# A change to a kernel

A Trainium2 kernel in Tile. Each change is traced through the code before it is run; then its result is given, and at the end why.

## The inputs

From the reference program:

~~~python
D_MODEL = 1024
BATCH = 1
SEQ = 512
DEPTH = 2
CHUNK = 64
N_MIXERS = 2
N_LAYERS_A = (DEPTH + 1) // 2
N_LAYERS_B = DEPTH // 2
A_HEADS = 8
A_HEAD_DIM = 64
A_V_DIM = 2 * A_HEAD_DIM
Q_BLOCK = 128
T5_BUCKETS = 32
T5_MAX_DIST = 1024
B_HEADS = 16
B_HEAD_DIM = D_MODEL // B_HEADS
LEFT_CHUNKS = 8
BAND = (LEFT_CHUNKS + 1) * CHUNK
MAX_REL = 256
N_EXPERTS = 16
N_GROUPS = 4
E_PER_GROUP = N_EXPERTS // N_GROUPS
TOPK_GROUPS = 1
TOP_K = 2
D_FF_EXPERT = 512
NORM_EPS = 1e-6
NEG_INF = -1e30
kernel_name = "hybrid_diffattn_chunkattn_grouped_moe"
_drawn_inputs = setup_inputs
def setup_inputs(seed: int = 0) -> dict:
    key = jax.random.key(seed)
    ks = jax.random.split(key, 24)
    D, F, E = D_MODEL, D_FF_EXPERT, N_EXPERTS
    nrm = lambda k, shape, s: jax.random.normal(k, shape, jnp.float32) * s
    gain = lambda k, shape: 1.0 + 0.02 * jax.random.normal(k, shape, jnp.float32)
    return {
        "x": nrm(ks[0], (BATCH, SEQ, D), 1.0),
        "c": nrm(ks[1], (BATCH, D), 1.0),
        "ada_w": nrm(ks[2], (DEPTH, D, 6 * D), 0.5 * D ** -0.5),
        "ada_b": nrm(ks[3], (DEPTH, 6 * D), 0.01),
        "norm_mix_g": gain(ks[4], (DEPTH, D)),
        "norm_ffn_g": gain(ks[5], (DEPTH, D)),
        "t5_bias": nrm(ks[6], (T5_BUCKETS, A_HEADS), 0.2),
        "a_w_qkv": nrm(ks[7], (N_LAYERS_A, D, 3 * D), D ** -0.5),
        "a_q_gain": gain(ks[8], (N_LAYERS_A, A_HEAD_DIM)),
        "a_k_gain": gain(ks[9], (N_LAYERS_A, A_HEAD_DIM)),
        "a_lambda": nrm(ks[10], (N_LAYERS_A, 4, A_HEAD_DIM), 0.1),
        "a_subln_g": gain(ks[11], (N_LAYERS_A, A_V_DIM)),
        "a_w_o": nrm(ks[12], (N_LAYERS_A, D, D), D ** -0.5),
        "b_w_qkv": nrm(ks[13], (N_LAYERS_B, D, 3 * D), D ** -0.5),
        "b_q_gain": gain(ks[14], (N_LAYERS_B, B_HEAD_DIM)),
        "b_k_gain": gain(ks[15], (N_LAYERS_B, B_HEAD_DIM)),
        "b_rel_bias": nrm(ks[16], (N_LAYERS_B, B_HEADS, 2 * MAX_REL + 1), 0.2),
        "b_w_o": nrm(ks[17], (N_LAYERS_B, D, D), D ** -0.5),
        "router_w": nrm(ks[18], (D, E), D ** -0.5),
        "router_bias": nrm(ks[19], (E,), 0.01),
        "moe_w_gate": nrm(ks[20], (DEPTH, E, D, F), D ** -0.5),
        "moe_w_up": nrm(ks[21], (DEPTH, E, D, F), D ** -0.5),
        "moe_w_down": nrm(ks[22], (DEPTH, E, F, D), F ** -0.5),
    }
def setup_inputs(seed=0):
    import zlib
    import numpy as np
    out = dict(_drawn_inputs(seed))
    spreads = {}
    factors = {'norm_mix_g': 4.612,
     'a_q_gain': 7.605,
     'a_k_gain': 5.93,
     'a_subln_g': 3.519,
     'b_q_gain': 8.0,
     'b_k_gain': 8.0,
     'b_rel_bias': 4.97}
    for name, (base, spread) in spreads.items():
        noise = np.random.default_rng([zlib.crc32(name.encode()), seed]).standard_normal(out[name].shape)
        drawn = base * np.exp(spread * noise) if base else spread * noise
        out[name] = __import__('jax').numpy.asarray(drawn.astype(out[name].dtype))
    for name, factor in factors.items():
        out[name] = (out[name] * factor).astype(out[name].dtype)
    return out
~~~

## The kernel

This version passes the check below. Parts that the changes do not touch are left out, as marked.

~~~python
import math
from contextlib import ExitStack
import numpy as np
import concourse.bass as bass
import concourse.tile as tile
from concourse import mybir
from concourse._compat import with_exitstack
F32 = mybir.dt.float32
F32R = mybir.dt.float32r
BF = mybir.dt.bfloat16
F16 = mybir.dt.float16
I32 = mybir.dt.int32
AF = mybir.ActivationFunctionType
OP = mybir.AluOpType
AX = mybir.AxisListType
PSUM = bass.MemoryType.PSUM
DRAM = bass.MemoryType.DRAM
D = 1024
S = 512
NT = S // 128
NE = 16
FF = 512
EPS = 1e-6
# ... lines 24 to 26 left out
class Ring:
    def __init__(self, nc, pool, tag, bufs):
        self.nc, self.pool, self.tag, self.bufs = nc, pool, tag, bufs
        self.todo, self.ready, self.live = [], [], []
    def add(self, items):
        self.todo.extend(items)
        self.pump()
# ... lines 34 to 40 left out
    def take(self):
        return self.ready.pop(0)
    def done(self, t):
        for v in self.live:
            if v[0] is t:
                v[1] = True
        while self.live and self.live[0][1]:
            self.live.pop(0)
        self.pump()
def run_streams(streams):
    live = [[g, float(tot), 0.0] for g, tot in streams]
# ... lines 52 to 66 left out
):
    nc = tc.nc
    V, A, P, G = nc.vector, nc.scalar, nc.tensor, nc.gpsimd
    ctx.enter_context(tc.manual_schedule())
    const = ctx.enter_context(tc.tile_pool(name="const", bufs=1))
    small = ctx.enter_context(tc.tile_pool(name="small", bufs=3))
    dram = ctx.enter_context(tc.tile_pool(name="dram", bufs=1, space=DRAM))
    ringp = ctx.enter_context(tc.tile_pool(name="ring", bufs=1))
    psum = ctx.enter_context(tc.tile_pool(name="psum", bufs=1, space=PSUM))
    def bank(tag, bufs):
        return psum.tile([128, 512], F32, tag=tag, name=tag, bufs=bufs)
    def bc_row(ap, off, n):
        return bass.AP(tensor=ap.tensor, offset=ap.offset + off, ap=[[0, 128], [1, n]])
    def col(ap, off, p, n=1):
        return bass.AP(tensor=ap.tensor, offset=ap.offset + off, ap=[[n, p], [1, n]])
    def flip(b):
        v = b.rearrange("p (t i) -> p t i", i=128)
        return bass.AP(tensor=v.tensor, offset=v.offset + 127, ap=[list(v.ap[0]), list(v.ap[1]), [-1, 128]])
    bg = []
    def bg_step(n=1):
# ... lines 87 to 96 stand in the diff
            lambda: V.tensor_scalar(i, m.bitcast(I32), 1, None, op0=OP.logical_shift_right),
            lambda: V.tensor_scalar(y.bitcast(I32), i, -1, 0x5F3759DF, op0=OP.mult, op1=OP.add)]
        ops += 3 * [
            lambda: V.tensor_mul(t, y, m),
            lambda: V.scalar_tensor_tensor(t, t, -0.5, y, op0=OP.mult, op1=OP.mult),
            lambda: V.scalar_tensor_tensor(y, t, 1.5, y, op0=OP.add, op1=OP.mult)]
        if later:
            bg.extend(ops)
        else:
            for o in ops:
                o()
        return y
    xs = const.tile([128, NT, D], F32)
# ... lines 110 to 114 left out
    R_A = 3
    ring = Ring(nc, ringp, "ring", R_A)
    def ada_item(l, g, j):
        return bass.AP(tensor=ada_w.tensor, offset=ada_w.offset + (l * D + j) * 6 * D + g * 2048,
                       ap=[[8 * 6 * D, 128], [2048, 1], [1, 2048]])
    def qkv_item(w, blk, q):
        return bass.AP(tensor=w.tensor, offset=w.offset + blk * D + q * 256,
                       ap=[[8 * 3 * D, 128], [3 * D, 8], [1, 256]])
    def wo_item(w, q):
        return bass.AP(tensor=w.tensor, offset=w.offset + q * 256 * D,
                       ap=[[D, 128], [128 * D, 2], [1, D]])
    BLOCKS = []
    for q in range(4):
        BLOCKS += [("qkv", 0, q), ("qkv", 1, q), ("qkv", 2, q)]
        if q == 2:
            BLOCKS.append(("wo", 0, 0))
# ... lines 131 to 137 stand in the diff
            return qkv_item(a_w_qkv if l == 0 else b_w_qkv, i, q)
        return wo_item(a_w_o if l == 0 else b_w_o, q)
    items = [ada_item(0, 0, j) for j in range(8)] + [w_item(0, BLOCKS[0])]
    al = list(ada_list)
    for n in range(len(BLOCKS)):
        if n + 1 < len(BLOCKS):
            items.append(w_item(0, BLOCKS[n + 1]))
        for _ in range(ada_after[n]):
            items.append(ada_item(*al.pop(0)))
    ring.add(items)
    jp = const.tile([128, 128], I32)
    G.iota(jp, pattern=[[1, 128]], base=0, channel_multiplier=-1)
    ident = const.tile([128, 128], F32)
    V.tensor_scalar(ident, jp, 0.0, None, op0=OP.is_equal)
    before = const.tile([128, 128], F16)
    V.tensor_scalar(before, jp, 0.0, None, op0=OP.is_gt)
    ones_b = const.tile([128, 128], F16)
    V.memset(ones_b, 1.0)
    ones_f = const.tile([128, 1], F32)
    V.memset(ones_f, 1.0)
    slot1 = const.tile([128, 128], F16)
    G.iota(slot1, pattern=[[1, 128]], base=1, channel_multiplier=0,
           allow_small_or_imprecise_dtypes=True)
# ... lines 161 to 165 left out
    G.iota(tokid, pattern=[[128, NT], [0, NE]], base=-int(OOB), channel_multiplier=1,
           allow_small_or_imprecise_dtypes=True)
# ... lines 168 to 172 left out
    G.dma_start(rws, bass.AP(tensor=router_w.tensor, offset=router_w.offset,
                             ap=[[8 * NE, 128], [NE, 8], [1, NE]]))
# ... lines 175 to 177 left out
    gmix = const.tile([128, 2, 8], F32)
    gffn = const.tile([128, 2, 8], F32)
# ... lines 180 to 204 left out
    csil = const.tile([128, 8], F32)
    cth = const.tile([128, 8], F32)
    A.activation(cth, ccol, AF.Exp, scale=-1.0)
    V.tensor_scalar(cth, cth, 1.0, None, op0=OP.add)
    V.reciprocal(cth, cth)
    V.tensor_mul(csil, ccol, cth)
    modd = dram.tile([2, 6 * D], F32, name="modd")
# ... lines 212 to 214 left out
    with rset as rp:
# ... lines 216 to 218 left out
        G.dma_start(oh, t5_onehot)
        ra = rp.tile([8, RELW], F32)
        for o, n in ((0, 512), (512, 128)):
            b = bank("o", 1)
            P.matmul(b[0:8, :n], t5s, oh[:, o:o + n], start=True, stop=True)
            V.tensor_copy(ra[:, o:o + n], b[0:8, :n])
        G.dma_start(rowsA, ra)
        rbt = rp.tile([16, RELW], F32)
        G.dma_start(rbt[:, 256:RELW], bass.AP(tensor=b_rel_bias.tensor, offset=b_rel_bias.offset,
                                              ap=[[513, 16], [1, RELW - 256]]))
# ... lines 229 to 283 stand in the diff
        hT_hi = htp.tile([128, 8, S], F32R, name="hT_hi")
        hT_lo = htp.tile([128, 8, S], F32R, name="hT_lo")
        ssq = small.tile([128, NT], F32, tag="ssq", name="ssq")
        xn = []
        for t in range(NT):
            b = att.tile([128, D], F32, tag="big", name="big", bufs=4)
            A.activation(b, xs[:, t, :], AF.Square, accum_out=ssq[:, t:t + 1])
            xn.append(b)
        rs = rsqrt(NT, ssq, 1.0 / D, EPS)
        for t in range(NT):
            V.tensor_scalar(xn[t], xs[:, t, :], rs[:, t:t + 1], None, op0=OP.mult)
        if l == 0:
            for j in range(8):
# ... lines 297 to 328 stand in the diff
        def load_T(p):
            if p > 7:
                return
            n = 1 if l == 0 else 2
            rows = rowsA if l == 0 else rowsB
            for i in range(n):
                t = att.tile([128, 512], F32, tag="T", name="T", bufs=4)
                G.dma_start(t, bass.AP(tensor=rows.tensor, offset=rows.offset + (n * p + i) * RELW + 1,
# ... lines 337 to 391 stand in the diff
            while side:
                side.pop(0)()
            while pe_bg and kind == "wo":
                pe_bg.pop(0)()
            state["cur"] = nxt
# ... lines 397 to 416 stand in the diff
            bg_step(len(bg))
            i, q, raw = state.pop("post")
            t_ = att.tile([128, 2, S], F32, tag="qT" if i == 0 else "kT", name="qkT", bufs=2)
            for pr in range(2):
                b = bank("tr", 2)
                for t in range(NT):
                    P.transpose(b[:, 128 * t:128 * t + 128], raw[:, t, 128 * pr:128 * pr + 128], ident)
                if i == 0:
                    A.activation(t_[:, pr, :].rearrange("p (t i) -> p t i", i=128), flip(b), AF.Copy,
                                 scale=gain[:, l, :])
# ... lines 427 to 435 left out
        def att_stream(q):
# ... lines 437 to 441 left out
            def scores(pr, qt):
                nk = 128 * (qt + 1)
                st_ = small.tile([128, 6], F32, tag="st", name="st")
                pst, pl = [], []
                for m in range(2):
                    ps = bank("s", 2)
# ... lines 448 to 451 left out
                for m in range(2):
                    T = Tt[2 * q + pr, 0 if l == 0 else m]
                    p = att.tile([128, 512], F32, tag="p", name="p", bufs=4)
                    V.tensor_tensor_reduce(out=p[:, :nk], in0=pst[m][:, :nk], in1=T[:, 512 - nk:],
                                           scale=-1.0, scalar=3e38, op0=OP.add, op1=OP.min,
                                           accum_out=st_[:, m:m + 1])
                    A.activation(p[:, :nk], p[:, :nk], AF.Exp, scale=-1.0, bias=st_[:, m:m + 1],
                                 accum_out=st_[:, 2 + m:3 + m])
# ... lines 460 to 478 left out
            def turn(pr, qt, pl):
                nk = 128 * (qt + 1)
                r = []
                for m, p in enumerate(pl):
                    b = bank("tr", 2)
                    for kt in range(qt + 1):
                        s = slice(128 * kt, 128 * kt + 128)
                        P.transpose(b[:, s], p[:, s], ident)
                    pT = att.tile([128, 512], F32, tag="pT", name="pT", bufs=3)
                    if m == 0:
                        A.activation(pT[:, :nk], b[:, :nk], AF.Copy)
                    else:
                        V.tensor_copy(pT[:, :nk], b[:, :nk])
                    r.append(pT)
                return r
# ... lines 494 to 504 left out
                on = att.tile([128, 4, 128], F32, tag="on", name="on", bufs=2)
# ... lines 506 to 508 left out
                    osq = att.tile([128, 4, 128], F32, tag="hf", name="hf", bufs=2)
# ... lines 510 to 517 left out
            def finish_b(ohi, olo, pr, on):
                bg_step(len(bg))
                b = bank("tr", 2)
                for t in range(NT):
                    P.transpose(b[:, 128 * t:128 * t + 128], on[:, t, :], ident)
                oh_ = ohi[:, pr, :].rearrange("p (t i) -> p t i", i=128)
                A.activation(oh_, flip(b), AF.Copy)
                V.tensor_sub(olo[:, pr, :].rearrange("p (t i) -> p t i", i=128), flip(b), oh_.bitcast(F32))
            state["finish_b"] = finish_b
            steps = [(pr, qt) for pr in range(2) for qt in range(NT)]
# ... lines 528 to 541 stand in the diff
                    if wait == 0:
                        finish_b(*fin)
                        fin = None
                if prev and prev[1] == NT - 1:
                    fin, wait = (ohi, olo, prev[0], finish_a(prev[0])), 2
                prev = (pr, qt, weigh(*sc_)) if pr < 2 else None
# ... lines 548 to 566 stand in the diff
                state["finish_b"](*state.pop("fin"))
            if n == 3:
                hst.close()
                before_tail()
        return st, main_stream([idx["wo", 0, 3]])
    def weights_items(l):
        def gu(w, e, h):
            return bass.AP(tensor=w.tensor, offset=w.offset + (l * NE + e) * D * FF + h * 4 * FF,
                           ap=[[8 * FF, 128], [FF, 4], [1, FF]])
        def dn(e, h):
            return bass.AP(tensor=moe_w_down.tensor,
                           offset=moe_w_down.offset + (l * NE + e) * D * FF + h * 2 * D,
                           ap=[[4 * D, 128], [D, 2], [1, D]])
# ... lines 580 to 588 stand in the diff
        tp = ExitStack()
        trans = None
        hs = dram.tile([S, D], F32, name=f"hs{l}")
        yb = dram.tile([2 * S, D], F32, name=f"yb{l}")
        lgps = {}
        srw = small.tile([128, NE], F32, tag="srw", name="srw", bufs=2)
# ... lines 595 to 612 stand in the diff
                for j in range(8):
                    P.matmul(b[:, 0:NE], mcol[:, l, 2, j:j + 1].to_broadcast([128, 128]), rw[:, j, 0:NE],
                             start=(j == 0), stop=(j == 7))
# ... lines 616 to 647 stand in the diff
        mp = mst.enter_context(tc.tile_pool(name="moe", bufs=1))
# ... lines 649 to 683 stand in the diff
        V.tensor_scalar(sc, sc, 1.0, None, op0=OP.add)
        V.reciprocal(sc, sc)
        sel = rt.tile(E4, F32, name="sel")
        V.tensor_tensor(sel, sc, rb[:, None, :].to_broadcast(E4), op=OP.add)
        s4 = sel.rearrange("p t (g e) -> p (t g) e", e=4)
        def beats(src, n):
            sh = [128, n, 4, 4]
            gt = rt.tile(sh, F32, name=f"gt{n}")
            eq = rt.tile(sh, F32, name=f"eq{n}")
            i0, i1 = src[:, :, None, :].to_broadcast(sh), src[:, :, :, None].to_broadcast(sh)
            rk = rt.tile([128, n, 4], F32, name=f"rk{n}")
# ... lines 695 to 719 left out
        V.tensor_scalar(top, rk, 2.0, None, op0=OP.is_lt)
# ... lines 721 to 754 left out
        HG = 4
        hgs = [mp.tile([128, D], F32, name=f"hg{i}") for i in range(HG)]
        for t in hgs:
            G.memset(t, 0.0)
        def gather(e):
            G.indirect_dma_start(out=hgs[e % HG], out_offset=None, in_=hs,
                                 in_offset=bass.IndirectOffsetOnAxis(ap=idx[:, e, 0:1], axis=0),
                                 bounds_check=S - 1, oob_is_err=False)
        scats = []
        def scatter(e, y):
            s = G.indirect_dma_start(out=yb, out_offset=bass.IndirectOffsetOnAxis(ap=idx[:, e, 1:2], axis=0),
                                     in_=y, in_offset=None, bounds_check=2 * S - 1, oob_is_err=False)
            for o in scats:
                tc.declare_no_dep(s.ins, o.ins, reason="each row is written by one expert")
            scats.append(s)
# ... lines 770 to 777 stand in the diff
        b2 = bank("tr", 2)
        for t in range(NT):
            P.matmul(b2[:, 0:NE], ones_b, Mb[:, t, :], start=(t == 0), stop=(t == NT - 1))
        cmax = rt.tile([128, 1], F32, name="cmax")
# ... lines 782 to 788 stand in the diff
        wt = rt.tile(E4, F32, name="wt")
        def gate_weights():
            for k in range(2):
                V.tensor_mul(wt, sc, ohk[k])
                V.tensor_reduce(w12[:, k, :], wt, axis=AX.X, op=OP.add)
            V.tensor_add(w12[:, 2, :], w12[:, 0, :], w12[:, 1, :])
            V.reciprocal(w12[:, 2, :], w12[:, 2, :])
# ... lines 796 to 823 stand in the diff
            t = pool.tile([128, FF], F32, tag="th", name="th", bufs=2)
            A.activation(t, g, AF.Tanh, scale=0.5)
            V.scalar_tensor_tensor(t, t, 1.0, g, op0=OP.add, op1=OP.mult)
            return t
        def act2(t, u, pool):
            V.scalar_tensor_tensor(t, t, 0.5, u, op0=OP.mult, op1=OP.mult)
            return t
        def evac_y(banks, pool):
            y = pool.tile([128, D], F32, tag="y", name="y", bufs=2)
            for nb in range(2):
# ... lines 834 to 846 stand in the diff
            if e == 0:
                for k in range(4, NE, 4):
# ... lines 849 to 878 stand in the diff
                pe4 = op_.tile([128, NT], F32, name="pe4")
                ax4 = op_.tile([128, NT, 2], F16, name="ax4")
                ps4 = op_.tile([128, NT], F32, name="ps4")
                oho = op_.tile([128, NT, 128], F16, name="oho")
                hgo = op_.tile([128, D], F32, name="hgo")
                ixo = op_.tile([128, 2], I32, name="ixo")
                G.memset(hgo, 0.0)
# ... lines 886 to 897 stand in the diff
                            V.tensor_scalar(oho[:, t, :], slot1, ps4[:, t:t + 1], None, op0=OP.is_equal)
                        b = bank("tr", 2)
                        for t in range(NT):
                            P.matmul(b[:, 0:2], oho[:, t, :], ax4[:, t, :], start=(t == 0), stop=(t == NT - 1))
                        V.tensor_scalar(ixo, b[:, 0:2], OOB, None, op0=OP.add)
                        G.indirect_dma_start(out=hgo, out_offset=None, in_=hs,
                                             in_offset=bass.IndirectOffsetOnAxis(ap=ixo[:, 0:1], axis=0),
# ... lines 905 to 919 stand in the diff
                            in_=evac_y(yo, op_), in_offset=None, bounds_check=2 * S - 1, oob_is_err=False)
        with tc.tile_pool(name="comb", bufs=2, side="right") as cp:
            for t in range(NT):
                for k in range(2):
                    y = cp.tile([128, D], F32, tag=f"yc{k}", name="yc", bufs=NT)
                    nc.sync.dma_start(y, yb[k * S + 128 * t:k * S + 128 * t + 128, :])
                    V.scalar_tensor_tensor(xs[:, t, :], y, w12[:, k, t:t + 1], xs[:, t, :],
                                           op0=OP.mult, op1=OP.add)
                if l == 1:
                    G.dma_start(out.rearrange("b (t p) d -> p (b t) d", p=128)[:, t, :], xs[:, t, :])
        mst.close()
def _t5_onehot():
    rel = np.arange(RELW) - S
    nb, mx = 16, 8
# ... lines 934 to 943 left out
def kernel(**inputs):
# ... lines 945 to 951 left out
    for name in _INS + ["t5_onehot"]:
        a = np.ascontiguousarray(ins[name])
        arrays[f"in_{name}_dram"] = a
        args.append(nc.dram_tensor(f"in_{name}_dram", a.shape, mybir.dt.from_np(a.dtype),
                                   kind="ExternalInput").ap())
    for i, (shape, dtype) in enumerate(_OUTS):
        args.append(nc.dram_tensor(f"out_{i}_dram", shape, mybir.dt.from_np(np.dtype(dtype)),
                                   kind="ExternalOutput").ap())
# ... lines 960 to 963 left out
~~~

## The check

Each version is built for the chip and then run in the instruction-level simulator with its race detector on. The run must end, and the outputs must be finite and agree with the reference within bounds. A version can fail by a data race, a semaphore race, a deadlock, NaN or inf, wrong values, a read of memory that it has not written, or a refusal by the build. The simulator fills memory that was never written with NaN and refuses most reads of bytes that still belong to an earlier tile. Tile gives a tile its slot at its first write; tiles of one tag take their slots in the order in which the code first writes them, while other ready work may be reordered; a deadlock over slots is found when the kernel is built. The race detector takes semaphore waits and drains, with what follows from them, as order. Queue order serves between TensorE's matmuls and transposes, except in the row-tile case below; on another engine it does not order a compute instruction's write after an earlier compute instruction's read, whatever the distance. It also counts as data races, when nothing orders them, two engines on one PSUM bank and 32-partition quadrant, reads included; two matmuls from different row tiles of one tiling mode into one bank and quadrant; and two Pool instructions in which different Q7 cores both read or both write the same 16 partitions, the cores being counted from each operand's start partition. A wait on an engine's compute instruction covers its earlier compute instructions. Most reads of SBUF or PSUM bytes last written under another tensor's name are refused, padding included.

## Change 1, to the kernel above

~~~diff
--- before.py
+++ after.py
@@ -87,10 +87,10 @@
         for _ in range(n):
             if bg:
                 bg.pop(0)()
-    def rsqrt(n, src, scale, eps, later=False):
+    def rsqrt(n, src, scale, eps, later=False, out=None):
         m = small.tile([128, n], F32, tag="rq_m", name="rq_m")
         i = small.tile([128, n], I32, tag="rq_i", name="rq_i")
-        y = small.tile([128, n], F32, tag="rq_y", name="rq_y")
+        y = small.tile([128, n], F32, tag="rq_y", name="rq_y") if out is None else out
         t = small.tile([128, n], F32, tag="rq_t", name="rq_t")
         ops = [
             lambda: V.tensor_scalar(m, src, scale, eps, op0=OP.mult, op1=OP.add),
@@ -131,7 +131,7 @@
     BLOCKS += [("wo", 0, 1), ("wo", 0, 2), ("wo", 0, 3)]
     ADA_SEQ = [(0, 1), (0, 2), (1, 0), (1, 1), (1, 2)]
     ada_list = [(l, g, j) for l, g in ADA_SEQ for j in range(8)]
-    ada_after = [3] * 13 + [1, 0, 0]
+    ada_after = [0, 4, 4] + [3] * 10 + [2, 0, 0]
     def w_item(l, b):
         kind, i, q = b
         if kind == "qkv":
@@ -229,55 +229,57 @@
         V.tensor_copy(rbt[:, 0:256], rbt[:, 256:257].to_broadcast([16, 256]))
         G.dma_start(rowsB, rbt)
     adap = ctx.enter_context(tc.tile_pool(name="adap", bufs=1))
+    wsp = ctx.enter_context(tc.tile_pool(name="wsp", bufs=4))
+    def split_half(raw, k, scale=None):
+        s = slice(1024 * k, 1024 * k + 1024)
+        hi = wsp.tile([128, 1024], F32R, tag="whi", name="whi")
+        lo = wsp.tile([128, 1024], F32R, tag="wlo", name="wlo")
+        if scale is not None:
+            V.tensor_mul(raw[:, s], raw[:, s], scale)
+        A.activation(hi, raw[:, s], AF.Copy)
+        V.tensor_sub(lo, raw[:, s], hi.bitcast(F32))
+        return hi, lo
     mod_ps = {}
     mcol = const.tile([128, 2, 4, 8], F32)
     pe_bg = []
-    def cols(mr, n0, o, g=None):
-        cb = bank("tr", 2)
-        for hf in range(2):
-            n = n0 + hf
-            for j2 in range(8):
-                P.matmul(cb[64 * hf:64 * hf + 64, j2:j2 + 1],
-                         mr[32 * n:32 * n + 1, j2:512:8], ones_f[32 * n:32 * n + 1, :],
-                         start=True, stop=True)
-        if g is None:
-            V.tensor_copy(o, cb[:, 0:8])
-        else:
-            V.scalar_tensor_tensor(o, cb[:, 0:8], 1.0, g, op0=OP.add, op1=OP.mult)
+    def cols(mr, outs):
+        for k in range(2):
+            cb = bank("tr", 2)
+            for j in range(4):
+                P.transpose(cb[0:64, 128 * j:128 * j + 128], mr[:, 4 * k + j:512:8], ident)
+            for n, o, g in outs:
+                for hf in range(2):
+                    V.tensor_copy(o[64 * hf:64 * hf + 64, 4 * k:4 * k + 4], cb[0:64, 32 * (n + hf):512:128])
+        for n, o, g in outs:
+            if g is not None:
+                V.scalar_tensor_tensor(o, o, 1.0, g, op0=OP.add, op1=OP.mult)
     def ada_chunk(l, g, j):
         t = ring.take()
         if j == 0:
             mod_ps[0] = bank("ada", 1)
             ab = adap.tile([128, 512], F32, tag="adab", name="adab", bufs=1)
             for n in range(4):
-                G.dma_start(ab[32 * n:32 * n + 1, :],
+                G.dma_start(ab[32 * n:32 * n + 32, :],
                             bass.AP(tensor=ada_b.tensor,
                                     offset=ada_b.offset + l * 6 * D + g * 2048 + n * 512,
-                                    ap=[[512, 1], [1, 512]]))
+                                    ap=[[0, 32], [1, 512]]))
             mod_ps[1] = ab
         for n in range(4):
-            P.matmul(mod_ps[0][32 * n:32 * n + 1, :], csil[:, j:j + 1], t[:, n * 512:n * 512 + 512],
-                     start=(j == 0), stop=(j == 7))
+            P.matmul(mod_ps[0][32 * n:32 * n + 32, :], csil[:, j:j + 1].to_broadcast([128, 32]),
+                     t[:, n * 512:n * 512 + 512], start=(j == 0), stop=(j == 7))
         ring.done(t)
         if j < 7:
             return
         mr = adap.tile([128, 512], F32, tag="modrow", name="modrow", bufs=1)
-        for n in range(4):
-            V.tensor_add(mr[32 * n:32 * n + 1, :], mod_ps[0][32 * n:32 * n + 1, :],
-                         mod_ps[1][32 * n:32 * n + 1, :])
-            if g:
-                o = g * 2048 + n * 512
-                G.dma_start(modd[l:l + 1, o:o + 512], mr[32 * n:32 * n + 1, :])
-        if g == 0:
-            pe_bg.append(lambda: cols(mr, 0, mcol[:, l, 0, :]))
-            pe_bg.append(lambda: cols(mr, 2, mcol[:, l, 1, :], gmix[:, l, :]))
-        elif g == 1:
-            pe_bg.append(lambda: cols(mr, 2, mcol[:, l, 2, :]))
-        else:
-            pe_bg.append(lambda: cols(mr, 0, mcol[:, l, 3, :], gffn[:, l, :]))
+        V.tensor_add(mr, mod_ps[0], mod_ps[1])
+        for n in ((), (0, 1), (2, 3))[g]:
+            o = g * 2048 + n * 512
+            G.dma_start(modd[l:l + 1, o:o + 512], mr[32 * n:32 * n + 1, :])
+        outs = ([(0, mcol[:, l, 0, :], None), (2, mcol[:, l, 1, :], gmix[:, l, :])],
+                [(2, mcol[:, l, 2, :], None)], [(0, mcol[:, l, 3, :], gffn[:, l, :])])[g]
+        pe_bg.append(lambda: cols(mr, outs))
     def mixer(l, on_x, before_tail):
         st = ExitStack()
-        wsp = st.enter_context(tc.tile_pool(name="wsp", bufs=2))
         att = st.enter_context(tc.tile_pool(name="att", bufs=1))
         hst = ExitStack()
         htp = hst.enter_context(tc.tile_pool(name="htp", bufs=1, side="right"))
@@ -297,32 +299,47 @@
                 ada_chunk(0, 0, j)
             while pe_bg:
                 pe_bg.pop(0)()
+        state = {}
         def load_split(i):
             raw = ring.take()
-            hi = wsp.tile([128, 2048], F32R, tag="whi", name="whi")
-            lo = wsp.tile([128, 2048], F32R, tag="wlo", name="wlo")
+            parts = []
             def piece(k):
-                s = slice(512 * k, 512 * k + 512)
-                if BLOCKS[i][0] == "wo":
-                    V.tensor_mul(raw[:, s], raw[:, s], g1[:, 512 * (k % 2):512 * (k % 2) + 512])
-                A.activation(hi[:, s], raw[:, s], AF.Copy)
-                V.tensor_sub(lo[:, s], raw[:, s], hi[:, s].bitcast(F32))
-                if k == 3:
+                parts.append(split_half(raw, k, state["g1"] if BLOCKS[i][0] == "wo" else None))
+                if k == 1:
                     ring.done(raw)
-            return hi, lo, piece
+            return parts, piece
         cur = load_split(0)
-        for k in range(4):
-            cur[2](k)
+        cur[1](0)
+        cur[1](1)
+        acc = [bank("mm", 2), bank("mm", 2), bank("s", 2), bank("s", 2)]
+        raw0 = att.tile([128, NT, 256], F32, tag="g1", name="raw0", bufs=1)
+        def acc_j(j):
+            wh, wl = cur[0][j // 4]
+            w = slice(256 * (j % 4), 256 * (j % 4) + 256)
+            for t in range(NT):
+                for i, (a, b) in enumerate(((hT_hi, wh), (hT_lo, wh), (hT_hi, wl))):
+                    P.matmul(acc[t][:, :256], a[:, j, 128 * t:128 * t + 128], b[:, w],
+                             start=(j == 0 and i == 0), stop=(j == 7 and i == 2))
         for j in range(8):
             b = bank("tr", 2)
             for t in range(NT):
                 P.transpose(b[:, 128 * t:128 * t + 128], xn[t][:, j:D:8], ident)
             sj, bj = mcol[:, l, 1, j:j + 1], mcol[:, l, 0, j:j + 1]
+            f = att.tile([128, 512], F32, tag="hf", name="hf", bufs=2)
             A.activation(hT_hi[:, j, :], b, AF.Identity, scale=sj, bias=bj)
-            f = att.tile([128, 512], F32, tag="hf", name="hf", bufs=2)
-            V.tensor_scalar(f, b, sj, bj, op0=OP.mult, op1=OP.add)
-            (V if j % 2 else G).tensor_sub(hT_lo[:, j, :], f, hT_hi[:, j, :].bitcast(F32))
-        g1 = att.tile([128, D], F32, name="g1")
+            if j % 2:
+                A.activation(f, b, AF.Identity, scale=sj, bias=bj)
+            else:
+                V.tensor_scalar(f, b, sj, bj, op0=OP.mult, op1=OP.add)
+            V.tensor_sub(hT_lo[:, j, :], f, hT_hi[:, j, :].bitcast(F32))
+            if j:
+                acc_j(j - 1)
+        acc_j(7)
+        for t in range(NT):
+            A.activation(raw0[:, t, :], acc[t][:, :256], AF.Copy)
+        state["cur"] = load_split(1)
+        state["cur"][1](0)
+        state["cur"][1](1)
         qkvT = {}
         Tt = {}
         oT = {}
@@ -337,55 +354,70 @@
                                        ap=[[1, 128], [1, 512]]))
                 G.memset(t[64:128, 448:512], NEG)
                 Tt[p, i] = t
-        state = {"cur": cur}
+        def post_qk(i, q, raw):
+            sq = att.tile([128, NT, 256], F32, tag="big", name="big", bufs=4)
+            A.activation(sq, raw, AF.Square)
+            ss = small.tile([128, 16], F32, tag="ss", name="ss")
+            bg.extend([lambda: None] * 4)
+            bg.append(lambda: V.tensor_reduce(ss, sq.rearrange("p t (h d) -> p (t h) d", d=64),
+                                              axis=AX.X, op=OP.add))
+            r = rsqrt(16, ss, 1.0 / 64, EPS, later=True)
+            v3 = raw.rearrange("p t (h d) -> p (t h) d", d=64)
+            bg.append(lambda: V.tensor_mul(v3, v3, r[:, :, None].to_broadcast([128, 16, 64])))
+            state["post"] = (i, q, raw)
         def main_block(n):
             kind, i, q = BLOCKS[n]
-            hi, lo, _ = state["cur"]
+            parts, _ = state["cur"]
             nxt = load_split(n + 1) if n + 1 < len(BLOCKS) else None
             adas = []
             if l == 0:
                 adas = [ada_list.pop(0) for _ in range(ada_after[n])]
-            side = [lambda k=k: nxt[2](k) for k in range(4)] if nxt else []
+            side = [lambda k=k: nxt[1](k) for k in range(2)] if nxt else []
             side += [lambda a=a: ada_chunk(*a) for a in adas]
+            slots_ = [1, 3, 5, 7, 9, 11] if kind == "qkv" else [1, 3, 4, 5, 6]
+            n_y = 0
+            def tick():
+                nonlocal n_y
+                n_y += 1
+                bg_step(2)
+                if pe_bg and n_y in (3, 5):
+                    pe_bg.pop(0)()
+                if side and n_y >= slots_[-len(side)] and n_y in slots_:
+                    side.pop(0)()
             if kind == "qkv":
                 raw = att.tile([128, NT, 256], F32, tag="v" if i == 2 else "big", name="raw",
                                bufs=2 if i == 2 else 4)
-            n_y = 0
             for t in range(NT):
                 ts_ = slice(128 * t, 128 * t + 128)
                 if kind == "qkv":
                     ps = bank("mm", 2)
                     k = 0
                     for j in range(8):
-                        w = slice(256 * j, 256 * j + 256)
+                        hi, lo = parts[j // 4]
+                        w = slice(256 * (j % 4), 256 * (j % 4) + 256)
                         for a, b in ((hT_hi, hi), (hT_lo, hi), (hT_hi, lo)):
                             P.matmul(ps[:, :256], a[:, j, ts_], b[:, w], start=(k == 0), stop=(k == 23))
                             k += 1
                             if k == 24:
                                 A.activation(raw[:, t, :], ps[:, :256], AF.Copy)
                             if k % 8 == 0:
-                                bg_step(2)
-                                n_y += 1
-                                if pe_bg and n_y in (3, 5):
-                                    pe_bg.pop(0)()
-                                if side and (n_y % 2 or len(side) > 12 - n_y):
-                                    side.pop(0)()
+                                tick()
                                 yield 870.0
                 else:
                     ohi, olo = oT[q]
                     for nb in range(2):
                         ps = bank("mm", 2)
                         k = 0
+                        ns = slice(512 * nb, 512 * nb + 512)
                         for j in range(2):
-                            w = slice(D * j + 512 * nb, D * j + 512 * nb + 512)
+                            hi, lo = parts[j]
                             for a, b in ((ohi, hi), (olo, hi), (ohi, lo)):
-                                P.matmul(ps, a[:, j, ts_], b[:, w], start=(k == 0), stop=(k == 5))
+                                P.matmul(ps, a[:, j, ts_], b[:, ns], start=(k == 0), stop=(k == 5))
                                 k += 1
-                        ns = slice(512 * nb, 512 * nb + 512)
                         V.tensor_add(xs[:, t, ns], xs[:, t, ns], ps)
-                        bg_step(2)
-                        if side:
-                            side.pop(0)()
+                        if q == 3:
+                            bg_step(5)
+                        tick()
                         yield 1300.0
                     if q == 3 and t:
                         on_x(t - 1)
@@ -397,20 +429,10 @@
             if kind == "wo":
                 if q == 3:
                     on_x(NT - 1)
-                return
-            if i == 2:
+            elif i == 2:
                 qkvT[q, 2] = raw
-                return
-            sq = att.tile([128, NT, 256], F32, tag="big", name="big", bufs=4)
-            A.activation(sq, raw, AF.Square)
-            ss = small.tile([128, 16], F32, tag="ss", name="ss")
-            bg.extend([lambda: None] * 4)
-            bg.append(lambda: V.tensor_reduce(ss, sq.rearrange("p t (h d) -> p (t h) d", d=64),
-                                              axis=AX.X, op=OP.add))
-            r = rsqrt(16, ss, 1.0 / 64, EPS, later=True)
-            v3 = raw.rearrange("p t (h d) -> p (t h) d", d=64)
-            bg.append(lambda: V.tensor_mul(v3, v3, r[:, :, None].to_broadcast([128, 16, 64])))
-            state["post"] = (i, q, raw)
+            else:
+                post_qk(i, q, raw)
         def flush_post():
             if "post" not in state:
                 return
@@ -528,14 +550,14 @@
             prev, fin = None, state.pop("fin", None)
             wait = 2
             for pr, qt in steps + [(2, 0)]:
-                if prev:
-                    pT = turn(*prev)
                 if pr < 2:
                     if qt == 0:
                         load_T(2 * q + pr + 1)
                     sc_ = scores(pr, qt)
-                yield 1.0
+                    yield 1.0
                 if prev:
+                    pT = turn(*prev)
+                    yield 1.0
                     values(prev[0], prev[1], pT)
                 if fin:
                     wait -= 1
@@ -548,19 +570,22 @@
                 yield 1.0
             state["fin"] = fin
         def att_cost():
-            return 18.0
+            return 25.5
         idx = {b: n for n, b in enumerate(BLOCKS)}
         groups = []
         for q in range(4):
             groups.append([idx["qkv", i, q] for i in range(3)] + ([idx["wo", 0, 0]] if q == 2 else []))
         groups.append([idx["wo", 0, 1], idx["wo", 0, 2]])
         load_T(0)
+        groups[0] = groups[0][1:]
+        post_qk(0, 0, raw0)
         for n, ns in enumerate(groups):
             streams = [(main_stream(ns), 4 * 2600.0 * len(ns) * (1.25 if n == 4 else 1.0))]
             if 1 <= n <= 4:
                 streams.append((att_stream(n - 1), att_cost()))
             if n == 1:
-                G.dma_start(g1, bc_row(modd, l * 6 * D + 2 * D, D))
+                state["g1"] = att.tile([128, D], F32, tag="g1", name="g1", bufs=1)
+                G.dma_start(state["g1"], bc_row(modd, l * 6 * D + 2 * D, D))
             run_streams(streams)
             flush_post()
             if n == 4:
@@ -580,9 +605,9 @@
         it = []
         for e in range(NE + 1):
             if e < NE:
-                it += [gu(moe_w_gate, e, 0), gu(moe_w_gate, e, 1), gu(moe_w_up, e, 0), gu(moe_w_up, e, 1)]
+                it += [("gu", gu(w, e, h)) for w in (moe_w_gate, moe_w_up) for h in range(2)]
             if e:
-                it += [dn(e - 1, 0), dn(e - 1, 1)]
+                it += [("dn", dn(e - 1, h)) for h in range(2)]
         return it
     R_M = 5
     for l in range(2):
@@ -595,18 +620,12 @@
         rstd = small.tile([128, NT], F32, tag="rstd", name="rstd", bufs=2)
         T = {}
         def before_tail():
-            p = T["p"] = tp.enter_context(tc.tile_pool(name="trans", bufs=1, side="right"))
-            T["a2"] = p.tile([128, D], F32, name="a2")
-            T["s2"] = p.tile([128, D], F32, name="s2")
-            T["gf"] = p.tile([128, D], F32, name="gf")
-            G.dma_start(T["s2"], bc_row(modd, l * 6 * D + 3 * D, D))
-            G.dma_start(T["a2"], bc_row(modd, l * 6 * D + 4 * D, D))
-            G.dma_start(T["gf"], bc_row(norm_ffn_g, l * D, D))
+            T["p"] = tp.enter_context(tc.tile_pool(name="trans", bufs=1, side="right"))
             T["ss"] = small.tile([128, NT], F32, tag="ssx", name="ssx")
         def on_x(t):
             p = T["p"]
+            bg_step(len(bg))
             if t == 0:
-                V.scalar_tensor_tensor(T["a2"], T["a2"], 1.0, T["gf"], op0=OP.add, op1=OP.mult)
                 T["rwa"] = p.tile([128, 8, 32], F32, name="rwa")
                 V.tensor_mul(T["rwa"], rw, mcol[:, l, 3, :, None].to_broadcast([128, 8, 32]))
                 b = bank("tr", 2)
@@ -616,32 +635,32 @@
                 V.tensor_copy(srw, b[:, 0:NE])
                 lgps[0] = bank("ada", 1)
             hT = p.tile([128, 8, 128], F32, tag="hTr", name="hTr", bufs=2)
+            h = p.tile([128, D], F32, tag="h", name="h", bufs=2)
+            A.activation(h, xs[:, t, :], AF.Square, accum_out=T["ss"][:, t:t + 1])
             for k in range(2):
                 b = bank("tr", 2)
                 for j in range(4):
                     P.transpose(b[:, 128 * j:128 * j + 128], xs[:, t, 4 * k + j:D:8], ident)
-                if k:
-                    V.tensor_copy(hT[:, 4 * k:4 * k + 4, :], b)
-                else:
-                    A.activation(hT[:, 4 * k:4 * k + 4, :], b, AF.Copy)
+                V.tensor_copy(hT[:, 4 * k:4 * k + 4, :], b)
             for j in range(8):
                 P.matmul(lgps[0][32 * t:32 * t + 32, 0:128], T["rwa"][:, j, :], hT[:, j, :],
                          start=(j == 0), stop=(j == 7))
-            h = p.tile([128, D], F32, tag="h", name="h", bufs=3)
-            A.activation(h, xs[:, t, :], AF.Square, accum_out=T["ss"][:, t:t + 1])
-            T["h", t] = h
-            if t % 2 == 0:
+            rsqrt(1, T["ss"][:, t:t + 1], 1.0 / D, EPS, later=True, out=rstd[:, t:t + 1])
+            def rows():
+                A.activation(h, xs[:, t, :], AF.Copy, scale=rstd[:, t:t + 1])
+                nc.sync.dma_start(hs[128 * t:128 * t + 128, :], h)
+            if t < NT - 1:
+                bg.append(rows)
                 return
-            r = rsqrt(2, T["ss"][:, t - 1:t + 1], 1.0 / D, EPS)
-            V.tensor_copy(rstd[:, t - 1:t + 1], r)
-            for k in (t - 1, t):
-                h = T.pop(("h", k))
-                V.scalar_tensor_tensor(h, xs[:, k, :], rstd[:, k:k + 1], T["a2"], op0=OP.mult, op1=OP.mult)
-                G.tensor_add(h, h, T["s2"])
-                G.dma_start(hs[128 * k:128 * k + 128, :], h)
+            bg_step(len(bg))
+            T["lsb"] = p.tile([128, 128], F32, name="lsb")
+            A.activation(T["lsb"], lgps[0][:, 0:128], AF.Copy)
+            rows()
         ast, tail = mixer(l, on_x, before_tail)
         for _ in tail:
             pass
+        lgb = bank("tr", 2)
+        P.transpose(lgb[:, 0:128], T["lsb"], ident)
         tp.close()
         ast.close()
         mst = ExitStack()
@@ -649,35 +668,31 @@
         rst = ExitStack()
         mrp = rst.enter_context(tc.tile_pool(name="mring", bufs=1, side="right"))
         mring = Ring(nc, mrp, "mring", R_M)
-        wsp = rst.enter_context(tc.tile_pool(name="wspm", bufs=3, side="right"))
         items = weights_items(l)
-        which = [0 if i % (R_A + R_M) < R_A else 1 for i in range(len(items))]
-        ring.add([a for a, w in zip(items, which) if w == 0])
-        mring.add([a for a, w in zip(items, which) if w == 1])
+        pieces = [(k, ring if i % (R_A + R_M) < R_A else mring) for i, (k, _) in enumerate(items)]
+        for r in (ring, mring):
+            r.add([a for (_, a), (_, w) in zip(items, pieces) if w is r])
         if l == 0:
             ring.add([w_item(1, b) for b in BLOCKS])
-        split_q = []
+        split_q, down_q, open_ = [], [], []
         def split_next():
-            if not which:
+            if open_:
+                r, raw = open_.pop()
+                split_q.append(split_half(raw, 1))
+                r.done(raw)
                 return
-            r = ring if which.pop(0) == 0 else mring
-            raw = r.take()
-            hi = wsp.tile([128, 2048], F32R, tag="whi", name="whi")
-            lo = wsp.tile([128, 2048], F32R, tag="wlo", name="wlo")
-            for s in (slice(0, 1024), slice(1024, 2048)):
-                A.activation(hi[:, s], raw[:, s], AF.Copy)
-            for eng, s in ((V, slice(0, 1024)), (V, slice(1024, 1536)), (G, slice(1536, 2048))):
-                eng.tensor_sub(lo[:, s], raw[:, s], hi[:, s].bitcast(F32))
-            r.done(raw)
-            split_q.append((hi, lo))
+            while pieces and pieces[0][0] == "dn":
+                r = pieces.pop(0)[1]
+                down_q.append((r, r.take()))
+            if pieces:
+                r = pieces.pop(0)[1]
+                raw = r.take()
+                split_q.append(split_half(raw, 0))
+                open_.append((r, raw))
         rt = mp
-        lsb = rt.tile([128, 128], F32, name="lsb")
-        V.tensor_copy(lsb, lgps[0][:, 0:128])
-        b = bank("tr", 2)
-        P.transpose(b[:, 0:128], lsb, ident)
         E4 = [128, NT, NE]
         sc = rt.tile(E4, F32, name="sc")
-        V.tensor_tensor(sc, b[:, 0:128].rearrange("p (t e) -> p t e", e=32)[:, :, :NE],
+        V.tensor_tensor(sc, lgb[:, 0:128].rearrange("p (t e) -> p t e", e=32)[:, :, :NE],
                         rstd[:, :, None].to_broadcast(E4), op=OP.mult)
         V.tensor_tensor(sc, sc, srw[:, None, :].to_broadcast(E4), op=OP.add)
         A.activation(sc, sc, AF.Exp, scale=-1.0)
@@ -770,8 +785,8 @@
         slots([0, 1])
         gather(0)
         gather(1)
-        split_next()
-        split_next()
+        for _ in range(4):
+            split_next()
         slots([2, 3])
         gather(2)
         gather(3)
@@ -782,7 +797,6 @@
         V.tensor_reduce(cmax, b2[:, 0:NE], axis=AX.X, op=OP.max)
         flag = rt.tile([1, 1], I32, name="flag")
         V.tensor_copy(flag, cmax[0:1, :])
-        split_next()
         g2 = mp.tile([128, D], F32, name="g2")
         G.dma_start(g2, bc_row(modd, l * 6 * D + 5 * D, D))
         w12 = rt.tile([128, 3, NT], F32, name="w12")
@@ -796,28 +810,39 @@
             for k in range(2):
                 V.tensor_mul(w12[:, k, :], w12[:, k, :], w12[:, 2, :])
         hgT, gps, ups, he, heT = {}, {}, {}, {}, {}
-        def t_rows(src, pool, tag, step, n, bufs=2):
-            hi = pool.tile([128, n, 128], F32R, tag=tag + "h", name=tag + "h", bufs=bufs)
-            lo = pool.tile([128, n, 128], F32R, tag=tag + "l", name=tag + "l", bufs=bufs)
+        def t_cols(src, pool, tag, step, n, bufs=1):
+            d = pool.tile([128, n, 128], F32, tag=tag, name=tag, bufs=bufs)
             for k in range(n // 4):
                 b = bank("tr", 2)
                 for j in range(4):
                     P.transpose(b[:, 128 * j:128 * j + 128], src[:, 4 * k + j:n * 128:step], ident)
+                if n == 4:
+                    A.activation(d, b, AF.Copy)
+                else:
+                    for j in range(4 * k, 4 * k + 4):
+                        A.activation(d[:, j, :], b[:, 128 * (j % 4):128 * (j % 4) + 128], AF.Identity,
+                                     scale=mcol[:, l, 3, j:j + 1], bias=mcol[:, l, 2, j:j + 1])
+            return d
+        def t_rows(src):
+            f = t_cols(src, mp, "hgTf", 8, 8)
+            hi = mp.tile([128, 8, 128], F32R, tag="hgTh", name="hgTh")
+            lo = mp.tile([128, 8, 128], F32R, tag="hgTl", name="hgTl")
+            for k in range(2):
                 s = slice(4 * k, 4 * k + 4)
-                A.activation(hi[:, s, :], b, AF.Copy)
-                V.tensor_sub(lo[:, s, :], b.rearrange("p (j r) -> p j r", r=128), hi[:, s, :].bitcast(F32))
+                A.activation(hi[:, s, :], f[:, s, :], AF.Copy)
+                V.tensor_sub(lo[:, s, :], f[:, s, :], hi[:, s, :].bitcast(F32))
             return hi, lo
         def three(o, lh, ll, wh, wl, first, last):
             for i, (a, b) in enumerate(((lh, wh), (ll, wh), (lh, wl))):
                 P.matmul(o, a, b, start=(first and i == 0), stop=(last and i == 2))
         def half(lhs, tag):
             b = bank(tag, 2)
-            for k in range(2):
+            for k in range(4):
                 wh, wl = split_q.pop(0)
-                for j in range(4):
+                for j in range(2):
                     w = slice(512 * j, 512 * j + 512)
-                    three(b, lhs[0][:, 4 * k + j, :], lhs[1][:, 4 * k + j, :], wh[:, w], wl[:, w],
-                          k == 0 and j == 0, k == 1 and j == 3)
+                    three(b, lhs[0][:, 2 * k + j, :], lhs[1][:, 2 * k + j, :], wh[:, w], wl[:, w],
+                          k == 0 and j == 0, k == 3 and j == 1)
                 split_next()
             return b
         def act1(g, pool):
@@ -834,13 +859,13 @@
                 s = slice(512 * nb, 512 * nb + 512)
                 V.tensor_mul(y[:, s], banks[nb], g2[:, s])
             return y
-        hgT[0] = t_rows(hgs[0], mp, "hgT", 8, 8)
+        hgT[0] = t_rows(hgs[0])
         for e in range(NE + 1):
             if e < NE:
                 g = half(hgT[e], "mm")
                 th = act1(g, mp)
             if e:
-                heT[e - 1] = t_rows(he.pop(e - 1), mp, "heT", 4, 4)
+                heT[e - 1] = t_cols(he.pop(e - 1), mp, "heT", 4, 4, 2)
             if e < NE:
                 u = half(hgT[e], "s")
                 he[e] = act2(th, u, mp)
@@ -849,30 +874,22 @@
                     slots(list(range(k, k + 4)))
                 gate_weights()
             if e + 1 < NE:
-                hgT[e + 1] = t_rows(hgs[(e + 1) % HG], mp, "hgT", 8, 8)
+                hgT[e + 1] = t_rows(hgs[(e + 1) % HG])
                 if e + HG < NE:
                     gather(e + HG)
             if e:
                 yb2 = [bank("o", 1), bank("ada", 1)]
                 hT_ = heT.pop(e - 1)
                 for k in range(2):
-                    wh, wl = split_q.pop(0)
+                    r, wd = down_q.pop(0)
                     for nb in range(2):
                         for j in range(2):
                             w = slice(D * j + 512 * nb, D * j + 512 * nb + 512)
-                            three(yb2[nb], hT_[0][:, 2 * k + j, :], hT_[1][:, 2 * k + j, :], wh[:, w], wl[:, w],
-                                  k == 0 and j == 0, k == 1 and j == 1)
-                    split_next()
+                            P.matmul(yb2[nb], hT_[:, 2 * k + j, :], wd[:, w],
+                                     start=(k == 0 and j == 0), stop=(k == 1 and j == 1))
+                    r.done(wd)
                 scatter(e - 1, evac_y(yb2, mp))
         rst.close()
-        def t_cols(src, pool, tag, step, n):
-            d = pool.tile([128, n, 128], F32, tag=tag, name=tag)
-            for k in range(n // 4):
-                b = bank("tr", 2)
-                for j in range(4):
-                    P.transpose(b[:, 128 * j:128 * j + 128], src[:, 4 * k + j:n * 128:step], ident)
-                A.activation(d[:, 4 * k:4 * k + 4, :], b, AF.Copy)
-            return d
         cv = nc.values_load(flag[0:1, 0:1], min_val=0, max_val=S)
         with tc.If(cv > 128):
             with tc.tile_pool(name="ovf", bufs=1, side="right") as op_:
@@ -886,12 +903,14 @@
                 with tc.For_i(0, NE, 1) as ev:
                     V.tensor_copy(pe4, posm[:, :, bass.ds(ev, 1)])
                     V.tensor_copy(ax4, aux[:, :, bass.ds(ev, 1), :])
-                    wg = op_.tile([128, 8, FF], F32, name="wg")
-                    wu = op_.tile([128, 8, FF], F32, name="wu")
-                    wd = op_.tile([128, 4, D], F32, name="wd")
-                    nc.sync.dma_start(wg, moe_w_gate[l, bass.ds(ev, 1)].rearrange("o (p j) f -> p (o j) f", j=8))
-                    nc.sync.dma_start(wu, moe_w_up[l, bass.ds(ev, 1)].rearrange("o (p j) f -> p (o j) f", j=8))
-                    nc.sync.dma_start(wd, moe_w_down[l, bass.ds(ev, 1)].rearrange("o (p j) f -> p (o j) f", j=4))
+                    wsrc = [w[l, bass.ds(ev, 1)].rearrange("o (p j) f -> p (o j) f", p=128)
+                            for w in (moe_w_gate, moe_w_up, moe_w_down)]
+                    def chunk(i, h):
+                        n = 2 if i == 2 else 4
+                        w = op_.tile([128, 2048], F32, tag="wo", name="wo", bufs=2)
+                        w = w.rearrange("p (a b) -> p a b", a=n)
+                        nc.sync.dma_start(w, wsrc[i][:, n * h:n * h + n, :])
+                        return w
                     for s in range(1, NT):
                         V.tensor_scalar(ps4, pe4, -128.0 * s, None, op0=OP.add)
                         for t in range(NT):
@@ -905,15 +924,19 @@
                                              bounds_check=S - 1, oob_is_err=False)
                         hTo = t_cols(hgo, op_, "hTo", 8, 8)
                         gb, ub = bank("mm", 2), bank("s", 2)
-                        for w, bb in ((wg, gb), (wu, ub)):
+                        for i, bb in enumerate((gb, ub)):
                             for j in range(8):
-                                P.matmul(bb, hTo[:, j, :], w[:, j, :], start=(j == 0), stop=(j == 7))
+                                if j % 4 == 0:
+                                    w = chunk(i, j // 4)
+                                P.matmul(bb, hTo[:, j, :], w[:, j % 4, :], start=(j == 0), stop=(j == 7))
                         heo = act2(act1(gb, op_), ub, op_)
                         heTo = t_cols(heo, op_, "heTo", 4, 4)
                         yo = [bank("o", 1), bank("ada", 1)]
-                        for nb in range(2):
-                            for j in range(4):
-                                P.matmul(yo[nb], heTo[:, j, :], wd[:, j, 512 * nb:512 * nb + 512],
+                        for j in range(4):
+                            if j % 2 == 0:
+                                w = chunk(2, j // 2)
+                            for nb in range(2):
+                                P.matmul(yo[nb], heTo[:, j, :], w[:, j % 2, 512 * nb:512 * nb + 512],
                                          start=(j == 0), stop=(j == 3))
                         G.indirect_dma_start(
                             out=yb, out_offset=bass.IndirectOffsetOnAxis(ap=ixo[:, 1:2], axis=0),
~~~

### Trace

1. Hunks in order.
   - `rsqrt` gains `out`.
   - `ada_after` is reweighted.
   - `wsp` becomes one pool with 4 bufs of 1024 columns, filled by `split_half`.
   - `cols` uses transposes; `ada_chunk` writes 32-row blocks.
   - `load_split` makes two pieces.
   - Block 0 moves into `acc_j` on banks mm×2 and s×2, evacuated to `raw0` under tag `g1`.
   - `post_qk` and `tick` appear.
   - Attention issues scores before turn.
   - `weights_items` is tagged gu/dn.
   - `on_x` defers rsqrt and rows; `lsb` moves to `trans`.
   - MoE splits gu in halves and uses raw fp32 down weights.
   - `t_cols` applies the affine.
   - Overflow weights come through `chunk`.

2. `ada_after` has 3+10+3 = 16 entries, and BLOCKS has 12+4 = 16. The sum is 0+4+4+30+2 = 40, equal to `ada_list`. Ring order is w0, w1, w2, a×4, w3, a×4. The takes are load_split(0), load_split(1), then main_block(1) takes w2 and runs four chunks. Block 0 is no longer run, but its count is 0, so nothing is skipped. In `tick`, six side entries use slots 1,3,5,7,9,11 of 12 ticks; a wo block with five uses 1,3,4,5,6 of 8. Pieces come before the chunks, so the in-order `live` list is not blocked.

3. Ada rows. The four matmuls have M=32 at partitions 0, 32, 64 and 96, so all 128 rows of the bank are written. Each `start` clears only its own bank × quadrant, as the Trainium skill's PSUM page states. `ab` gets 32 rows per n by a zero source step. Hence `V.tensor_add(mr, mod_ps[0], mod_ps[1])` reads only written bytes, and the full transpose meets no NaN.

4. `cols`. The transpose input is [128,64], the output `cb[0:64, 128j:...]`, so cb[i,128j+r] = mr[r, 8i+4k+j]. The read `32*(n+hf):512:128` gives four columns, for n+hf=3: 96, 224, 352, 480. Element 512hf+8i+4k+j lands at partition 64hf+i, column 4k+j, the 8p+j layout. Only written partitions 0–63 are read. `modrow` has one buffer: group (0,1) ends in block 2 and its `cols` runs in block 3 at tick 3; the next write is in block 5. (1,2) ends in block 13 and is drained there.

5. Does modd still hold what is read? g=1 stores n=0,1, offsets 2D to 3D, read by the `g1` DMA at group 1 after blocks 1 and 2 have run 4+4 chunks. g=2 stores n=2,3, offset 5D, read as `g2`. Offsets 3D and 4D have lost both their stores and their readers, so the sets agree.

6. `raw0` shares tag `g1`, 4096 bytes each. Does g1 overwrite a live raw0? Its last reads are the square, the in-place multiply and the transposes in `flush_post`, all issued no later than the end of group 0; the g1 DMA is written after that call, so the slot wait points backward. The wo split first reads `state["g1"]` while main_block(8) runs, in group 2.

7. `acc` holds four banks for t=0..3 while transposes use only `tr`. For j=0,i=0 start is set; for j=7,i=2 stop. acc_j(j-1) follows the j-th transposes, so hT columns are written first. Weight `cur[0][j//4]`, columns 256*(j%4), equals the old 256*j. Evacuation precedes any later mm or s tile. PSUM totals tr 2, mm 2, s 2, o 1, ada 1 = 8.

8. `wsp` slots. Cur holds 2 pairs and nxt 2, four in all; the next pair waits only for earlier readers. It takes 4·2·4 KiB = 32 KiB, as the old 2·2·8 KiB did. In MoE it replaces 48 KiB.

9. Attention. scores(n) writes two `p` tiles while two of n−1 are untransposed: 4 of 4 bufs, with n−2 already turned. pT peaks at 2 of 3. `turn` evacuates each `tr` bank before yielding. `weigh` is left out; the four-tile count uses only printed allocations. No cycle appears there.

10. `on_x`. h has 2 bufs. rows(t) sits in `bg` after its rsqrt and is flushed at the head of on_x(t+1), before h(t+2) can be written. For t=3, `bg_step(len(bg))` finishes rstd before rows(). rstd gets its four columns at t=0..3. `lsb` is copied after all four quadrants of `lgps` are written, and transposed before `tp.close()`; `lgb` is read before the next `tr` tile in the printed text. hs is written by the sync queue and gathered by Pool. Queue order would not serve, as the Trainium skill's DMA page says, but both name the tile `hs`, so the dependency carries a completion wait.

11. Affine relocation. hs is x·rstd. `t_cols` with n=8 applies scale mcol 3 and bias mcol 2 for feature 8p+j, matching columns `4k+j:1024:8`. Padding slots take the bias, but their scatter index is out of bounds. The overflow path uses the same function, so both agree. The router already used rwa, srw and rstd.

12. Ring counts in MoE. 64 gu items give 128 halves, and 32 calls of `half` pop 4 each. Four initial calls keep the queue at 4. At e=1 the u half first takes dn(0), then splits gu(2); dn(0) is popped at the end of e=1. Four items are needed while dn stays live: at most 3 fall in `ring`, at most 4 in `mring`. On the last trip, call 129 takes items 92–95, all mring; 91 is done and 87 was done earlier, so 92–95 fit in 5 slots and `ready` is not empty. Later calls find nothing.

13. Bufs of hgTh and hgTl fall to 1. hgT[e+1] is written after the u half of e has issued, so no forward wait. Weight row 2k+j with two 512-column rows per half matches. Down: rows 4p+2k+j against heT column 2k+j, both fp32, each output one bank.

14. Overflow. chunk(i,h) rows 4h..4h+3 match j%4; down uses j//2 and j%2. Two banks accumulate interleaved but are separate. Two slots of 8 KiB replace 48 KiB of weights, and each release lies in an earlier matmul. The slice of a dynamically indexed view uses static middle indices.

15. The riskiest new access is raw0 sharing its slot with g1, closed by `flush_post()` no later than the end of group 0. Next are the in-order rings with down tiles held raw, closed by the 92–95 count. No traced step reaches a failure; the remaining doubt lies in left-out lines such as `main_stream` and `Ring.pump`. The forecast is that it passes.

Verdict before the run: it passes the check (chance of passing: 84 in 100).

### Result

The version passed the check.

## Why change 1 passed

A near version deadlocked:

~~~text
DeadlockException: Deadlock detected!
Tile h_3838 (needed by I-3839, InstActivation from kernel.py::638) is waiting for a slot of tag 'h' (without tag= or offset=, a tile's tag is its name) of pool 'trans' (bufs=2); all of that tag's slots are held by h_3761, h_3812.
If the tiles on a line above must be live at the same time, raise bufs= for their tag or give some of them another tag.
  line 984, in kernel: with _tile.TileContext(nc) as tc:
~~~

From that version to this one:

~~~diff
--- before.py
+++ after.py
@@ -417,5 +417,5 @@
                         V.tensor_add(xs[:, t, ns], xs[:, t, ns], ps)
                         if q == 3:
-                            bg_step(2)
+                            bg_step(5)
                         tick()
                         yield 1300.0
@@ -625,4 +625,5 @@
         def on_x(t):
             p = T["p"]
+            bg_step(len(bg))
             if t == 0:
                 T["rwa"] = p.tile([128, 8, 32], F32, name="rwa")
@@ -816,21 +817,19 @@
                 for j in range(4):
                     P.transpose(b[:, 128 * j:128 * j + 128], src[:, 4 * k + j:n * 128:step], ident)
-                A.activation(d[:, 4 * k:4 * k + 4, :], b, AF.Copy)
+                if n == 4:
+                    A.activation(d, b, AF.Copy)
+                else:
+                    for j in range(4 * k, 4 * k + 4):
+                        A.activation(d[:, j, :], b[:, 128 * (j % 4):128 * (j % 4) + 128], AF.Identity,
+                                     scale=mcol[:, l, 3, j:j + 1], bias=mcol[:, l, 2, j:j + 1])
             return d
         def t_rows(src):
+            f = t_cols(src, mp, "hgTf", 8, 8)
             hi = mp.tile([128, 8, 128], F32R, tag="hgTh", name="hgTh")
             lo = mp.tile([128, 8, 128], F32R, tag="hgTl", name="hgTl")
             for k in range(2):
-                b = bank("tr", 2)
-                for j in range(4):
-                    P.transpose(b[:, 128 * j:128 * j + 128], src[:, 4 * k + j:D:8], ident)
                 s = slice(4 * k, 4 * k + 4)
-                f = mp.tile([128, 4, 128], F32, tag="hgTf", name="hgTf")
-                for j in range(4):
-                    A.activation(f[:, j, :], b[:, 128 * j:128 * j + 128], AF.Identity,
-                                 scale=mcol[:, l, 3, 4 * k + j:4 * k + j + 1],
-                                 bias=mcol[:, l, 2, 4 * k + j:4 * k + j + 1])
-                A.activation(hi[:, s, :], f, AF.Copy)
-                V.tensor_sub(lo[:, s, :], f, hi[:, s, :].bitcast(F32))
+                A.activation(hi[:, s, :], f[:, s, :], AF.Copy)
+                V.tensor_sub(lo[:, s, :], f[:, s, :], hi[:, s, :].bitcast(F32))
             return hi, lo
         def three(o, lh, ll, wh, wl, first, last):
~~~

The easiest place to break was tag `h` in `on_x`: `bufs=2`, with the last reader of each `h`, the DMA in `rows()`, deferred into `bg` for t below 3. By the code, each `on_x` for t below 3 appends 12 rsqrt operations plus `rows`, 13 entries.

In the near version a wo token block of q=3 popped 2·(2+2) = 8. By `on_x(2)`, 16 were gone, so `rows(0)`, the 13th entry, had been issued. `on_x(3)` follows `on_x(2)` with no token block between them. `rows(1)`, the 26th entry, was still in `bg`, behind the new `h` write. Both slots were held, and the code that would free one came later. The message names this: `h_3838` from `InstActivation` waits for a slot of tag `h`, held by `h_3761` and `h_3812`; these are likely the tiles of t=1 and t=2.

The passing version has `bg_step(len(bg))` at the head of `on_x`, so `rows(t-1)` is issued before `h(t+1)` is written. `bg_step(5)` also pops 2·(5+2) = 14 per token block, more than 13. By this count either line alone would suffice, though neither was run alone. The deciding rule comes from the code and the message: with each engine's order fixed by `tc.manual_schedule()`, a write waiting for a slot of its tag deadlocks the build if all of that tag's slots are held and every holder's last reader depends on work written behind that write on its engine. The near version gave no program, so nothing reached a chip.

The trace in hindsight. The forecast was right. Step 10 decided it: "rows(t) sits in `bg` after its rsqrt and is flushed at the head of on_x(t+1), before h(t+2) can be written" is exactly what the near version lacked. Step 15 ranked raw0 and the rings as riskiest and left this tag out. Step 12 is false in "On the last trip, call 129": calls 5 to 132 come from the 32 calls of `half`, so call 129 falls in the u half of e=15, while the last trip is e=16. Its 92–95 in `mring` recounts correctly. Steps 6 and 15 rested on left-out `main_stream` for when raw0's post is flushed, and step 9 on `weigh`. The pass settles the slot doubts about `p`, `g1` and the rings for the build and simulator.

To carry over. When a tile's last reader is moved into a deferred queue, count the entries pushed and popped between successive allocations of its tag, especially where two calls follow each other with no pops between, and confirm the reader is issued before the write that reuses its slot.
